# A change to a kernel

A Trainium2 kernel in raw Bass. Each change is traced through the code before it is run; then its result is given, and at the end why.

## The inputs

From the reference program:

~~~python
D_MODEL = 1024
BATCH = 1
SEQ = 512
DEPTH = 2
DEC_BATCH = 1
DEC_SEQ = 32
PAST_LEN = 1024
CHUNK = 64
N_MIXERS = 2
N_SB_LAYERS = (DEPTH + N_MIXERS - 1) // N_MIXERS
N_RW_LAYERS = DEPTH // N_MIXERS
SB_HEADS = 16
SB_HEAD_DIM = D_MODEL // SB_HEADS
Q_BLOCK = 128
RW_HEAD_DIM = 64
RW_HEADS = D_MODEL // RW_HEAD_DIM
RW_DECAY_LORA = max(32, int(round(1.8 * D_MODEL ** 0.5 / 32)) * 32)
RW_AAA_LORA = max(32, int(round(1.8 * D_MODEL ** 0.5 / 32)) * 32)
RW_MV_LORA = max(32, int(round(1.3 * D_MODEL ** 0.5 / 32)) * 32)
RW_GATE_LORA = max(32, int(round(0.6 * D_MODEL ** 0.8 / 32)) * 32)
RW_GN_EPS = 64e-5
N_MEM = 256
XA_HEADS = 4
XA_HEAD_DIM = D_MODEL // XA_HEADS
FFN_HIDDEN = ((8 * D_MODEL // 3 + 255) // 256) * 256
NORM_EPS = 1e-6
kernel_name = 'hybrid_stickbreak_rwkv7_stream'
~~~

The reference program's inputs, by name, type and shape:

~~~text
x_prompt: float32 [1, 512, 1024]
x_sample: float32 [1, 32, 1024]
mem_prompt: float32 [1, 256, 1024]
cache_sb_k: float32 [1, 1, 1024, 16, 64]
cache_sb_v: float32 [1, 1, 1024, 16, 64]
state_rwkv_wkv: float32 [1, 1, 16, 64, 64]
state_rwkv_shift: float32 [1, 1, 1024]
cache_mem_k: float32 [2, 1, 256, 4, 256]
cache_mem_v: float32 [2, 1, 256, 4, 256]
norm_mix: float32 [2, 1024]
norm_xattn: float32 [2, 1024]
norm_ffn: float32 [2, 1024]
norm_mem: float32 [2, 1024]
norm_final: float32 [1024]
sb_w_qkv: float32 [1, 1024, 3072]
sb_w_o: float32 [1, 1024, 1024]
rw_mu: float32 [1, 6, 1024]
rw_w_r: float32 [1, 1024, 1024]
rw_w_k: float32 [1, 1024, 1024]
rw_w_v: float32 [1, 1024, 1024]
rw_w_o: float32 [1, 1024, 1024]
rw_w0: float32 [1, 1024]
rw_w1: float32 [1, 1024, 64]
rw_w2: float32 [1, 64, 1024]
rw_a0: float32 [1, 1024]
rw_a1: float32 [1, 1024, 64]
rw_a2: float32 [1, 64, 1024]
rw_v0: float32 [0, 1024]
rw_v1: float32 [0, 1024, 32]
rw_v2: float32 [0, 32, 1024]
rw_g1: float32 [1, 1024, 160]
rw_g2: float32 [1, 160, 1024]
rw_k_k: float32 [1, 1024]
rw_k_a: float32 [1, 1024]
rw_r_k: float32 [1, 16, 64]
rw_lnx_w: float32 [1, 1024]
rw_lnx_b: float32 [1, 1024]
xa_w_q: float32 [2, 1024, 1024]
xa_w_kv: float32 [2, 1024, 2048]
xa_w_o: float32 [2, 1024, 1024]
ffn_w_gate_up: float32 [2, 1024, 5632]
ffn_w_down: float32 [2, 2816, 1024]
~~~

## The kernel

This version passes the check below. Parts that the changes do not touch are left out, as marked.

~~~python
from contextlib import ExitStack, contextmanager
import numpy as np
import concourse.bass as bass
from concourse import mybir
F32 = mybir.dt.float32
F32R = mybir.dt.float32r
I32 = mybir.dt.int32
BF16 = mybir.dt.bfloat16
ALU = mybir.AluOpType
ACT = mybir.ActivationFunctionType
AX_X = mybir.AxisListType.X
P = 128
D = 1024
KT = D // P
SEQ = 512
DEC = 32
T = SEQ + DEC
HALF = T // 2
PAST = 1024
NMEM = 256
HD = 64
PAIRS = D // P
XH = 4
# ... lines 24 to 29 left out
REGION = KT * T
# ... lines 31 to 35 left out
AHEAD = 2
SEMS_KEPT = 60
PRIMED = 1
# ... lines 39 to 41 left out
class Job:
    def __init__(self, n, kt, src, moving=None, parts=None, kp=P, m=lambda u: P, slot=lambda u: u,
# ... lines 44 to 47 left out
        self.bank = lambda q: 2 * q
# ... lines 49 to 62 left out
def done(c, job, u, it=0):
    return c.unit_done[u % RING], it * job.rounds + (job.base + u // RING + 1)
def out_of(c, job, u, it=0):
# ... lines 66 to 72 left out
class Parts:
    def __init__(self, c, high, low, k=KT, t=T, high_at=0):
        self.high = c.region(high, k, t, high_at, F32R)
        self.full, self.low = c.region(low, k, t), c.region(low, k, t, dtype=F32R)
class Core:
    def __init__(self, nc, ctx, ins, outs):
        self.nc, self.ctx, self.ins, self.outs = nc, ctx, ins, outs
        self.base = self.base_of(nc)
        ctx.enter_context(nc.sbuf_tensor("arena", [P, 10 * REGION], F32))
        self.views = {}
        self.ring, self.ring_r = self.aliased("weight_ring", [P, RING, UNIT_KT, P])
        self.high, self.high_r = self.aliased("weights_high", [P, 2, UNIT_KT, P])
        self.psum = ctx.enter_context(nc.psum_tensor("psum", [P, 8, 512], F32))
# ... lines 86 to 94 left out
        for sem in self.slot_emptied:
# ... lines 96 to 105 left out
    def sem(self, name, primed=False):
        self.stage_sems.append(self.nc.alloc_semaphore(f"{name}_{self.stages}"))
        if primed:
            self.nc.sync.sem_inc(self.stage_sems[-1], PRIMED)
        return self.stage_sems[-1]
# ... lines 111 to 122 left out
    def tile(self, name, shape, dtype=F32):
        return self.ctx.enter_context(self.nc.sbuf_tensor(name, shape, dtype))
# ... lines 125 to 136 left out
def take_low(c, low, full, high):
    return c.nc.vector.tensor_tensor(low, full, high.bitcast(F32), ALU.subtract)
# ... lines 139 to 155 left out
def multiply_unit(c, pe, job, it, u, x_ready=None, beside=None):
# ... lines 157 to 167 left out
        high, low = c.high_r[:, s % 2], c.ring_r[:, s]
# ... lines 169 to 191 left out
def split_unit(c, dve, job, it, u):
    s, n = u % RING, job.kt(u)
    full, low, high = c.ring[:, s, 0:n, :], c.ring_r[:, s, 0:n, :], c.high_r[:, s % 2, 0:n, :]
# ... lines 195 to 228 left out
class Split:
    def __init__(self, c, name, full, high, low):
        self.c, self.full, self.high_part, self.low_part = c, full, high, low
        self.high, self.low = c.sem(name + "_high"), c.sem(name + "_low")
# ... lines 233 to 248 left out
class Follow:
    def __init__(self, c, name, x, job, closing, gain=None, high=None, low=None):
        self.c, self.x, self.job, self.closing = c, x, job, closing
        self.gain, self.high_part, self.low_part = gain, high, low
        self.sq = [c.flat(9, T, at=i * T) for i in range(2)]
        self.total, self.inv, self.root = (c.flat(9, T, at=i * T) for i in (3, 4, 5))
        self.squared, self.totalled = c.sem(name + "_squared"), c.sem(name + "_totalled")
        self.high, self.low = c.sem(name + "_high"), c.sem(name + "_low")
        self.summed, self.meaned, self.inverted = (c.sem(name + x) for x in ("_summed", "_meaned", "_inverted"))
    def inverse(self):
        return self.inv.rearrange("p (a b) -> p a b", a=2)
    def add(self, dve, k):
        u, it = self.closing(k)
# ... lines 262 to 272 left out
    def take_low(self, dve, k):
        dve.wait_ge(self.high, k + 1)
        self.c.nc.vector.scalar_tensor_tensor(out=self.low_part[:, k, :], in0=self.x[:, k, :], scalar=self.gain[:, k:k + 1],
                                              in1=self.high_part[:, k, :].bitcast(F32), op0=ALU.mult, op1=ALU.subtract).then_inc(self.low, 1)
# ... lines 277 to 288 left out
    def take_root(self, act):
        nc, c = self.c.nc, self.c
        act.wait_ge(self.summed, 1)
        nc.scalar.activation(self.root.rearrange("p (a b) -> p a b", a=2), c.psum[:, 6:8, 0:HALF], ACT.Ln, scale=1.0 / D,
                             bias=c.eps[:, 0:1]).then_inc(self.meaned, 1)
        act.wait_ge(self.meaned, 1)
        nc.scalar.activation(self.inv, self.root, ACT.Exp, scale=-0.5).then_inc(self.inverted, 1)
class Norm:
    def __init__(self, c, name, x, gain, parts, tokens=T):
# ... lines 298 to 303 left out
        self.high, self.low = c.sem(name + "_high"), c.sem(name + "_low")
        self.meaned, self.rooted, self.inverted = (c.sem(name + x) for x in ("_meaned", "_rooted", "_inverted"))
    def inverse(self):
# ... lines 307 to 345 left out
def project(c, job, nxt, by_vector, by_scalar, beside=None, norm=None, by_pool=None, starts=None):
# ... lines 347 to 355 left out
        def _(sp):
            stream_weights(c, sp, job, nxt)
        @block.tensor
        def _(pe):
            if norm:
                norm.tensor(pe)
            multiply_units(c, pe, job, norm)
        if by_pool:
            @block.gpsimd
            def _(pool):
                by_pool(pool)
# ... lines 367 to 394 left out
def scaled_to(c, dst, norm, scale=1.0):
# ... lines 396 to 414 left out
class Selects:
    def __init__(self, c, name):
        self.nc, self.done, self.steps = c.nc, c.sem(name), 0
# ... lines 418 to 430 left out
def constants(c, rows, vectors):
    nc = c.nc
    c.ident = c.tile("ident", [P, P])
# ... lines 434 to 442 left out
        def _(act):
            rows.load(act)
        @block.sync
        def _(sp):
            vectors.load(sp, 0, 7)
        @block.gpsimd
        def _(pool):
            for t, v in ((c.ident, 1.0), (c.ones, 1.0), (c.later, -1.0)):
                sel.fill(pool, t, v)
            for i, value in enumerate((EPS, GN_EPS)):
                sel.step(pool, nc.gpsimd.memset(c.eps[:, i:i + 1], value))
            sel.keep(pool, c.ident[:], [[-1, P]], ALU.is_equal, 0, 1)
            sel.keep(pool, c.later[:], [[-1, P]], ALU.is_ge, 0, 1)
        @block.vector
        def _(dve):
            dve.wait_ge(sel.done, sel.steps)
            nc.vector.tensor_copy(c.ident_bf[:], c.ident[:]).then_inc(cast, 1)
            nc.vector.tensor_scalar(c.later_r[:], c.later[:], HD ** 0.5, None, ALU.mult).then_inc(cast, 1)
            nc.vector.tensor_scalar(c.neg_ones_r[:], c.ones[:], -HD ** 0.5, None, ALU.mult).then_inc(cast, 1)
            nc.vector.tensor_scalar(c.barred[:], c.later[:], float(2 ** 100), None, ALU.mult).then_inc(cast, 1)
            dve.wait_ge(cast, 4)
# ... lines 464 to 493 left out
class Vectors:
    def __init__(self, c):
        self.c = c
        self.stack = [c.flat(5, P), c.flat(5, P, at=P)[0:56, :]]
        self.landed, self.turned, self.copied = c.nc.alloc_semaphore("vectors_landed"), c.sem("vectors_turned"), c.sem("vectors_copied")
# ... lines 499 to 511 left out
    def turn(self, pe, bank):
        c = self.c
        pe.wait_ge(self.landed, 16 * len(self.loads))
        c.nc.tensor.transpose(c.psum[:, bank, 0:P], self.stack[0], c.ident[:])
        c.nc.tensor.transpose(c.psum[:, bank, P:P + 56], self.stack[1], c.ident[0:56, 0:56]).then_inc(self.turned, 1)
    def copy(self, dve, bank):
        dve.wait_ge(self.turned, 1)
        self.c.nc.vector.tensor_copy(self.c.columns[:], self.c.psum[:, bank, 0:P + 56]).then_inc(self.copied, 1)
class Rows:
    def __init__(self, c, sources, stage, x, junk, stats, diag, inv, high, low):
        self.c, self.sources, self.stage, self.x, self.junk = c, sources, stage, x, junk
        self.total, self.root, self.inv_rows = (stats[:, 8 * i:8 * i + len(sources)] for i in range(3))
        self.diag, self.inv, self.high_part, self.low_part = diag, inv, high, low
        self.landed = [c.nc.alloc_semaphore(f"x_rows_landed{m}") for m in range(len(sources))]
        self.turned, self.copied, self.high, self.low = (c.sem("x_" + n) for n in ("turned", "copied", "high", "low"))
        self.squared, self.rooted, self.inverted, self.spread, self.summed, self.ready = (
            c.sem("x_" + n) for n in ("squared", "rooted", "inverted", "diagonal", "inverse_spread", "inverse_ready"))
        self.fills = [(m, k) for m in range(len(sources)) for k in (0, 4)]
    def inverse(self):
# ... lines 531 to 534 left out
    def bank(self, i):
        return self.c.psum[:, 2 + i % 6, :]
    def turn(self, pe, i):
# ... lines 538 to 545 left out
    def copy(self, dve, i):
        m, k = self.fills[i]
        w = self.sources[m].shape[0]
        dve.wait_ge(self.turned, i + 1)
        self.c.nc.vector.tensor_copy(self.x[:, k:k + 4, m * P:m * P + w],
                                     self.bank(i).rearrange("p (j t) -> p j t", j=4)[:, :, 0:w]).then_inc(self.copied, 1)
# ... lines 552 to 560 left out
    def take_low(self, dve, gain, k):
        dve.wait_ge(self.high, k + 1)
        self.c.nc.vector.scalar_tensor_tensor(out=self.low_part[:, k, :], in0=self.x[:, k, :], scalar=gain[:, k:k + 1],
                                              in1=self.high_part[:, k, :].bitcast(F32), op0=ALU.mult, op1=ALU.subtract).then_inc(self.low, 1)
# ... lines 565 to 567 left out
        nc.scalar.activation(self.root, self.total, ACT.Ln, scale=1.0 / D, bias=self.c.eps[:, 0:1]).then_inc(self.rooted, 1)
        act.wait_ge(self.rooted, 1)
        nc.scalar.activation(self.inv_rows, self.root, ACT.Exp, scale=-0.5).then_inc(self.inverted, 1)
# ... lines 571 to 595 left out
def project_qkv(c, job, nxt, x_rows, vectors, qkv, k_rows, v_rows, k_new, v_new, by_pool, past_loads, k_stored, v_stored):
# ... lines 597 to 599 left out
    rows_turned, rows_copied, cleared = c.sem("qkv_rows_turned"), c.sem("qkv_rows_copied"), c.sem("new_rows_cleared")
# ... lines 601 to 603 left out
    def bank(f):
        return c.psum[:, 6 + f % 2, :]
    nc.scalar.preload_act_table_set("natural_log_exp_and_others")
    with c.stage() as block:
# ... lines 608 to 618 left out
        def _(pe):
            def turn(f):
# ... lines 621 to 642 left out
        def _(pool):
            nc.gpsimd.memset(x_rows.total[:, KEY_TILES:], 0.0).then_inc(cleared, 1)
            pool.wait_ge(cleared, 1)
            nc.gpsimd.memset(v_new, 0.0).then_inc(cleared, 1)
            x_rows.make_diagonals(pool)
            by_pool(pool)
# ... lines 649 to 691 left out
class Past:
    def __init__(self, c, k_at, v_at):
        self.c = c
        self.k, self.v = ([t.rearrange("p (t n) -> p t n", t=PAST_TILES) for t in at] for at in (k_at, v_at))
        self.k_landed, self.v_landed = ([c.nc.alloc_semaphore(f"past_{x}_landed{i}") for i in range(2)] for x in "kv")
# ... lines 697 to 702 left out
def stick_breaking(c, q, k, v_rows, v_new, past, o, spaces, v_stored, nxt):
# ... lines 704 to 706 left out
    def part(n, dtypes=(F32,)):
# ... lines 708 to 728 left out
    heads = [slice(0, HD), slice(HD, P)]
# ... lines 730 to 733 left out
    scored = {x: c.sem("scored_" + x) for x in ("x", "y", "s")}
# ... lines 735 to 738 left out
    o_done, o_copied, so_done, so_copied = c.sem("o_done"), c.sem("o_copied"), c.sem("sample_o_done"), c.sem("sample_o_copied")
    with c.stage() as block:
# ... lines 741 to 751 left out
        def _(pool):
            nc.gpsimd.memset(q_new, 0.0).then_inc(cleared, 1)
            pool.wait_ge(cleared, 1)
            for h, r in enumerate(heads):
                nc.gpsimd.tensor_copy(q_new[r, :, h * DEC:(h + 1) * DEC], q[r, :, SEQ:T]).then_inc(queries_padded, 1)
        @block.tensor
        def _(pe):
            mm = nc.tensor.matmul
# ... lines 760 to 941 left out
        def _(act):
            def exp(u, p):
                act.wait_ge(capped[u], p + 1)
                nc.scalar.activation(es[p % 2][u], es[p % 2][u], ACT.Exp, scale=HD ** -0.5).then_inc(exp_taken[u], 1)
# ... lines 946 to 992 left out
class Memory:
    def __init__(self, c, name, source, gain, rows, junk, stats, high, low):
        self.c, self.source, self.gain, self.rows, self.junk = c, source, gain, rows, junk
        self.total, self.root, self.inv = (stats[:, 2 * i:2 * i + 2] for i in range(3))
        self.high_part, self.low_part = high, low
        self.landed, self.squared, self.rooted, self.inverted, self.scaled, self.turned, self.high, self.low = (
            c.sem(name + x) for x in ("_landed", "_squared", "_rooted", "_inverted", "_scaled", "_turned", "_high", "_low"))
# ... lines 1000 to 1009 left out
        nc.scalar.activation(self.root, self.total, ACT.Ln, scale=1.0 / D, bias=self.c.eps[:, 0:1]).then_inc(self.rooted, 1)
        act.wait_ge(self.rooted, 1)
        nc.scalar.activation(self.inv, self.root, ACT.Exp, scale=-0.5).then_inc(self.inverted, 1)
# ... lines 1013 to 1015 left out
    def tile(self, k):
        return self.c.psum[:, 6 + k // 2 % 2, (k % 2) * NMEM:(k % 2 + 1) * NMEM]
    def turn(self, pe, g):
# ... lines 1019 to 1030 left out
    def take_low(self, dve, g):
        dve.wait_ge(self.high, 2 * g + 2)
        for k in (2 * g, 2 * g + 1):
            self.c.nc.vector.scalar_tensor_tensor(out=self.low_part[:, k, :], in0=self.tile(k), scalar=self.gain[:, k:k + 1],
                                                  in1=self.high_part[:, k, :].bitcast(F32), op0=ALU.mult, op1=ALU.subtract).then_inc(self.low, 1)
def mix_and_query(c, name, layer, o, kv, xq, nxt, mem, norm, kv_out, kv_rows, q_out, cached, s_kt, stored, split=None):
# ... lines 1037 to 1039 left out
    cached_landed, rows_turned, rows_copied = c.sem(name + "_cached_landed"), c.sem(name + "_rows_turned"), c.sem(name + "_rows_copied")
    cached_turned, cached_copied = c.sem(name + "_cached_turned"), c.sem(name + "_cached_copied")
    MT = NMEM // P
    with c.stage() as block:
        @block.sync
        def _(sp):
            stream_weights(c, sp, o, xq)
            stream_weights(c, sp, xq, kv)
            stream_weights(c, sp, kv, nxt)
        @block.tensor
        def _(pe):
            def turn_rows(i):
                pe.wait_ge(*out_of(c, kv, 4 * i + 3))
                if i == 0:
                    pe.wait_ge(cached_copied, 4)
                else:
                    pe.wait_ge(rows_copied, MT * i)
# ... lines 1057 to 1087 left out
        def _(pool):
            norm.pool(pool)
        @block.vector
        def _(dve):
            if split:
                split.vector(dve)
            for u in range(o.per):
# ... lines 1095 to 1101 left out
                if 2 <= u <= 5:
                    mem.take_low(dve, u - 2)
            norm.take_low(dve, KT - 1)
            for u in range(xq.per):
                dve.wait_ge(*done(c, xq, u))
                if u + AHEAD < xq.per:
                    split_unit(c, dve, xq, 0, u + AHEAD)
                else:
                    split_unit(c, dve, kv, 0, u + AHEAD - xq.per)
                if u == 0:
                    dve.wait_ge(norm.inverted, 1)
                nc.vector.scalar_tensor_tensor(out=halves(q_out[:, u:u + 1, :]), in0=psum_of(c, xq, u), scalar=(D // XH) ** -0.5,
                                               in1=norm.inverse(), op0=ALU.mult, op1=ALU.mult).then_inc(c.slot_emptied[xq.slot(u)], 1)
            for u in range(kv.per - AHEAD):
                dve.wait_ge(*done(c, kv, u))
                split_unit(c, dve, kv, 0, u + AHEAD)
        @block.scalar
        def _(act):
            def copy_rows(i):
                for m in range(MT):
                    act.wait_ge(rows_turned, MT * i + m + 1)
                    nc.scalar.copy(kv_rows[:, m, 4 * i * P:4 * (i + 1) * P], c.psum[:, 6 + m, :]).then_inc(rows_copied, 1)
# ... lines 1124 to 1137 left out
            for g in range(4):
                act.wait_ge(cached_turned, g + 1)
                nc.scalar.copy(s_kt[:, 2 * g:2 * g + 2, :], c.psum[:, 6 + g % 2, :].rearrange("p (j n) -> p j n", j=2)).then_inc(cached_copied, 1)
            for u in range(kv.per):
                act.wait_ge(*done(c, kv, u))
                nc.scalar.copy(kv_out[:, u, :], psum_of(c, kv, u)).then_inc(c.slot_emptied[kv.slot(u)], 1)
                if u in (7, 11, 15):
                    copy_rows(u // 4 - 1)
            copy_rows(3)
            act.wait_ge(rows_copied, 4 * MT)
            for i, out in enumerate(("prompt_mem_k", "prompt_mem_v")):
                act.dma_start(c.outs[out][layer, 0].rearrange("(m p) h d -> p m (h d)", p=P), kv_rows[:, :, i * D:(i + 1) * D]).then_inc(stored, 16)
def cross_attention(c, name, q, kv, kv_rows, s_kt, s_v, o, scratch, rows_stored, nxt):
    nc = c.nc
# ... lines 1152 to 1157 stand in the diff
        for w in spaces:
            if w[2] >= n:
                ap = c.flat(w[0], n, at=w[1])
                w[1] += n
# ... lines 1162 to 1299 stand in the diff
        job.begin(c)
    silu_taken, multiplied, high, low, scaled = (c.sem(name + x) for x in (
        "_silu_taken", "_multiplied", "_hidden_high", "_hidden_low", "_scaled"))
    down.ready = {0: (low, 8), 1: (low, 15), 2: (low, FT)}
    def two(ap):
        return ap.rearrange("p (a b) -> p a b", a=2)
    def gate(it, i):
        nc.vector.wait_ge(*done(c, up, 2 * i, it))
        nc.vector.tensor_tensor(two(gated[:, i, :]), c.psum[:, 4 * i:4 * i + 2, 0:HALF], norm.inverse(),
                                ALU.mult).then_inc(c.slot_emptied[2 * i], 1)
    def multiply(it, i):
        full, tile_high, tile_low = (t[:, bass.ds(it * 2 + i, 1), :] for t in (hidden.full, hidden.high, hidden.low))
        nc.vector.wait_ge(*done(c, up, 2 * i + 1, it))
        nc.vector.tensor_tensor(halves(full), c.psum[:, 4 * i + 2:4 * i + 4, 0:HALF], norm.inverse(),
# ... lines 1314 to 1320 left out
        take_low(c, tile_low, full, tile_high).then_inc(low, 1)
    with c.stage() as block:
        @block.sync
        def _(sp):
            stream_weights(c, sp, o, up)
            stream_weights(c, sp, up, down)
            stream_weights(c, sp, down, nxt)
        @block.tensor
        def _(pe):
# ... lines 1330 to 1339 left out
            with pe.Fori(1, up.iters) as it:
                for u in range(RING):
                    multiply_unit(c, pe, up, it, u)
            with pe.Fori(0, down.iters) as it:
# ... lines 1344 to 1347 left out
        def _(pool):
            norm.pool(pool)
            tail.pool(pool)
# ... lines 1351 to 1365 left out
        def _(dve):
# ... lines 1367 to 1376 left out
            dve.wait_ge(norm.inverted, 1)
# ... lines 1378 to 1403 left out
            dve.wait_ge(tail.inverted, 1)
            for k in range(KT):
                nc.vector.scalar_tensor_tensor(out=out[:, k, :], in0=tail.x[:, k, :], scalar=tail.gain[:, k:k + 1], in1=tail.inv,
                                               op0=ALU.mult, op1=ALU.mult).then_inc(scaled, 1)
            dve.wait_ge(scaled, KT)
class Mix:
    def __init__(self, c, name, h, xx, m, parts):
        self.c, self.h, self.xx, self.m, self.parts = c, h, xx, m, parts
        self.mixed, self.high, self.low = c.sem(name + "_mixed"), c.sem(name + "_high"), c.sem(name + "_low")
# ... lines 1413 to 1419 left out
    def take_low(self, dve, k):
        dve.wait_ge(self.high, k + 1)
        take_low(self.c, self.parts.low[:, k, :], self.parts.full[:, k, :], self.parts.high[:, k, :]).then_inc(self.low, 1)
def time_mix(c, r, k, v, h, xx, mixed, parts, A, B, R, K, V, bonus, gate_low):
# ... lines 1424 to 1442 left out
    lanes = [slice(0, HD), slice(HD, P)]
# ... lines 1444 to 1449 left out
    with c.stage() as block:
# ... lines 1451 to 1539 left out
        def _(dve):
# ... lines 1541 to 1591 left out
            def keys(p):
# ... lines 1593 to 1617 left out
            def weigh(p):
                dve.wait_ge(s["bonus_summed"], p + 1)
                dve.wait_ge(*out_of(c, v, p))
                dve.wait_ge(s["a_done"], p + 1)
                nc.vector.tensor_tensor(halves(bonus[:, p:p + 1, :]), c.psum[:, 6:8, 0:HALF], halves(V[:, p:p + 1, :]), ALU.mult).then_inc(s["bonus_done"], 1)
# ... lines 1623 to 1720 left out
class Quad:
    def __init__(self, take, q):
# ... lines 1723 to 1733 left out
        self.turned, self.x = take(L), take(L)
        self.w, self.u = take(L), take(L)
        self.state, self.faded = [take(L), take(L)], take(L)
def wkv(c, spaces, A, B, R, K, V, y, stored):
    nc = c.nc
    chunks = 1 + SEQ // L
    last = chunks - 1
# ... lines 1741 to 1767 left out
    def bank(q, b, n=L):
        return c.psum[:, 4 * q + b, 0:4 * n].rearrange("p (j n) -> p j n", j=4)
# ... lines 1770 to 1776 left out
    wide = c.flat(1, 6 * REGION).rearrange("p (r n) -> p r n", r=6)
# ... lines 1778 to 1784 left out
    with c.stage() as block:
        @block.sync
        def _(sp):
            sp.dma_start(rows_in.rearrange("i k (h j) -> i k h j", h=2), state_in).then_inc(landed, 16)
            for g in range(2):
                sp.wait_ge(final_copied, 2 * g + 2)
                sp.dma_start(state_out[g], rows_out[g].rearrange("i k (h j) -> i k h j", h=2)).then_inc(stored, 16)
# ... lines 1792 to 1938 left out
        def _(pe):
            mm, tr = nc.tensor.matmul, nc.tensor.transpose
# ... lines 1941 to 1946 left out
            def turn(dst, src):
                return four(dst, src, lambda j: c.ident64)
# ... lines 1949 to 1952 left out
            for i in range(chunks):
# ... lines 1954 to 1960 left out
                def scores(dst, lhs, z):
# ... lines 1962 to 2076 left out
class GroupNorm:
    def __init__(self, c, y, bonus, gate_low, gate_w, parts):
# ... lines 2079 to 2081 left out
        self.high, self.low = c.sem("gn_high"), c.sem("gn_low")
# ... lines 2083 to 2121 left out
    def bias(self, act, p):
# ... lines 2123 to 2130 left out
        nc.scalar.activation(inv, inv, ACT.Exp, scale=-0.5).then_inc(self.inverted, 1)
# ... lines 2132 to 2134 left out
    def scale(self, dve, p):
# ... lines 2136 to 2145 left out
    def take_low(self, dve, p):
        dve.wait_ge(self.high, p + 1)
        take_low(self.c, self.parts.low[:, p, :], self.parts.full[:, p, :], self.parts.high[:, p, :]).then_inc(self.low, 1)
def gate_and_query(c, name, layer, o, kv, xq, nxt, gn, mem, norm, kv_out, kv_rows, q_out, cached, s_kt, stored, states_stored):
# ... lines 2150 to 2152 left out
    cached_landed, rows_turned, rows_copied = c.sem(name + "_cached_landed"), c.sem(name + "_rows_turned"), c.sem(name + "_rows_copied")
    cached_turned, cached_copied = c.sem(name + "_cached_turned"), c.sem(name + "_cached_copied")
    MT = NMEM // P
    with c.stage() as block:
        @block.sync
        def _(sp):
            mem.load(sp)
            gn.load(sp)
            for u in range(RING):
                load_unit(c, sp, kv, 0, u)
            stream_weights(c, sp, kv, o)
            stream_weights(c, sp, o, xq)
            stream_weights(c, sp, xq, nxt)
# ... lines 2166 to 2221 left out
        def _(pool):
            norm.pool(pool)
        @block.vector
        def _(dve):
# ... lines 2226 to 2250 left out
            for u in range(xq.per):
# ... lines 2252 to 2254 left out
                if u == 0:
                    dve.wait_ge(norm.inverted, 1)
                nc.vector.scalar_tensor_tensor(out=halves(q_out[:, u:u + 1, :]), in0=psum_of(c, xq, u), scalar=(D // XH) ** -0.5,
                                               in1=norm.inverse(), op0=ALU.mult, op1=ALU.mult).then_inc(c.slot_emptied[xq.slot(u)], 1)
        @block.scalar
        def _(act):
            def keep(j):
                act.wait_ge(*done(c, kv, j))
                nc.scalar.copy(kv_out[:, j, :], psum_of(c, kv, j)).then_inc(c.slot_emptied[kv.slot(j)], 1)
            def copy_rows(i):
                for m in range(MT):
                    act.wait_ge(rows_turned, MT * i + m + 1)
                    nc.scalar.copy(kv_rows[:, m, 4 * i * P:4 * (i + 1) * P], c.psum[:, 6 + m, :]).then_inc(rows_copied, 1)
# ... lines 2268 to 2294 left out
            act.wait_ge(rows_copied, 4 * MT)
            for i, out in enumerate(("prompt_mem_k", "prompt_mem_v")):
                act.dma_start(c.outs[out][layer, 0].rearrange("(m p) h d -> p m (h d)", p=P), kv_rows[:, :, i * D:(i + 1) * D]).then_inc(stored, 16)
# ... lines 2298 to 2302 left out
            for g in range(4):
                act.wait_ge(cached_turned, g + 1)
                nc.scalar.copy(s_kt[:, 2 * g:2 * g + 2, :], c.psum[:, 6 + g % 2, :].rearrange("p (j n) -> p j n", j=2)).then_inc(cached_copied, 1)
def store_rows(c, name, x, stage, groups):
    nc = c.nc
    turned, copied, stored = c.sem(name + "_turned"), c.sem(name + "_copied"), c.sem(name + "_stored")
    steps = [(g, k) for g in range(len(groups)) for k in range(0, KT, 4)]
    with c.stage() as block:
        @block.tensor
        def _(pe):
            for i, (g, k) in enumerate(steps):
                t0, n, _ = groups[g]
                if i >= 4:
                    pe.wait_ge(copied, i - 3)
                for j in range(4):
                    last = nc.tensor.transpose(c.psum[0:n, i % 4, j * P:(j + 1) * P], x[:, k + j, t0:t0 + n], c.ident[:])
                last.then_inc(turned, 1)
        @block.vector
        def _(dve):
            for i, (g, k) in enumerate(steps):
                n = groups[g][1]
                dve.wait_ge(turned, i + 1)
                nc.vector.tensor_copy(stage[0:n, g, k * P:(k + 4) * P], c.psum[0:n, i % 4, :]).then_inc(copied, 1)
        @block.sync
        def _(sp):
            for g, (_, n, out) in enumerate(groups):
                sp.wait_ge(copied, 2 * g + 2)
                sp.dma_start(out, stage[0:n, g, :]).then_inc(stored, 16)
            sp.wait_ge(stored, 16 * len(groups))
def build(nc, ins, outs):
    with ExitStack() as ctx:
        c = Core(nc, ctx, ins, outs)
        x, h = c.region(0), c.region(1)
        h_parts, o_parts = Parts(c, 8, 1), Parts(c, 5, 1)
        xo_parts = Parts(c, 5, 2)
        xq_parts = [(c.region(2, dtype=F32R), c.region(r, dtype=F32R)) for r in (7, 5)]
        mem_parts = [[c.region(r, t=NMEM, at=i * KT * NMEM, dtype=F32R) for i in range(2)] for r in (8, 5)]
        ff_high, ff_low = c.region(8, dtype=F32R), c.region(1, dtype=F32R)
        qkv = c.region(2, k=3 * KT)
        xqs = [c.region(5), c.region(1)]
        hidden = Parts(c, 5, 2, k=FT)
# ... lines 2344 to 2350 stand in the diff
        w_qkv = ins["sb_w_qkv"][0]
        def square_job(w, high, low):
            return Job(KT, KT, columns(w), parts=lambda u: (high, low), per=KT, slot=lambda u: u % 3)
        def kv_job(layer):
            return Job(2 * KT, KT, columns(ins["xa_w_kv"][layer]), parts=lambda u: mem_parts[layer], tokens=NMEM,
                       per=2 * KT, slot=lambda u: u % (3 - layer))
        def up_job(layer):
            w = ins["ffn_w_gate_up"][layer].rearrange("(k p) m -> p k m", p=P)
            return Job(2 * FT, KT, lambda it, u: w[:, :, bass.ds(it * (2 * P) + (u // 2) * P + (u % 2) * FF, P)],
                       parts=lambda u: (ff_high, ff_low))
        def down_job(layer):
            w = ins["ffn_w_down"][layer].rearrange("(k p) m -> p k m", p=P)
            cuts = [0, 8, 15, FT]
            def part(u):
                return tuple(t[:, cuts[u % 3]:cuts[u % 3 + 1], :] for t in (hidden.high, hidden.low))
            return Job(3 * KT, lambda u: cuts[u % 3 + 1] - cuts[u % 3],
                       lambda it, u: w[:, cuts[u % 3]:cuts[u % 3 + 1], bass.ds(it * (4 * P) + (u // 3) * P, P)],
                       parts=part, slot=lambda u: u // 3, opens=lambda u: u % 3 == 0,
                       closes=lambda u: u % 3 == 2, per=3 * RING)
        qkv_job = Job(3 * KT, KT, lambda it, u: w_qkv.rearrange("(k p) m -> p k m", p=P)[:, :, (u * P + D) % (3 * D):(u * P + D) % (3 * D) + P],
# ... lines 2371 to 2375 left out
        for layer in range(DEPTH):
            layer_jobs.append(dict(
                kv=kv_job(layer), xq=square_job(ins["xa_w_q"][layer], *xq_parts[layer]),
                xo=square_job(ins["xa_w_o"][layer], xo_parts.high, xo_parts.low), up=up_job(layer), down=down_job(layer)))
        gate_low = c.flat(9, 2 * T).rearrange("p (k t) -> p k t", k=2)
        x_rows = Rows(c, [ins["x_prompt"][0].rearrange("(m p) d -> m p d", p=P)[m] for m in range(SEQ // P)] + [ins["x_sample"][0]],
                      c.flat(2, 5 * D).rearrange("p (m d) -> p m d", m=5), x, c.flat(9, D), c.flat(9, 24, at=D),
                      c.flat(9, 5 * P, at=D + 32).rearrange("p (m t) -> p m t", m=5), c.flat(9, T, at=2 * D), h_parts.high, h_parts.low)
        vectors = Vectors(c)
        constants(c, x_rows, vectors)
        layer_jobs[1]["kv"].bank = lambda q: q
# ... lines 2387 to 2392 left out
        def attend_memory(layer, o_job, split, nxt, gain, gn=None):
            jobs = layer_jobs[layer]
            n = f"xa{layer}"
            s_k, s_v = (ins[name][layer, 0].rearrange("m h d -> m (h d)") for name in ("cache_mem_k", "cache_mem_v"))
            mem = Memory(c, n + "_mem", ins["mem_prompt"][0], c.vec["norm_mem"][:, layer * KT:], mem_rows, junk, mem_stats, *mem_parts[layer])
            norm = Follow(c, n + "_norm", x, o_job, last_of, c.vec["norm_xattn"][:, layer * KT:], *xq_parts[layer])
            cached = [(s_k, s_rows[layer][0]), (s_v, s_rows[layer][1])]
            kv, rows, xq = kvs[layer], kv_rows[layer], xqs[layer]
# ... lines 2401 to 2445 left out
def kernel(**inputs):
# ... lines 2447 to 2452 left out
    for name in _INS:
        a = _np.ascontiguousarray(inputs[name])
        arrays[f"in_{name}_dram"] = a
        ins[name] = nc.dram_tensor(f"in_{name}_dram", a.shape, _mybir.dt.from_np(a.dtype), kind="ExternalInput").ap()
    for name, shape in _OUTS:
        outs[name] = nc.dram_tensor(f"out_{name}_dram", shape, _mybir.dt.float32, kind="ExternalOutput").ap()
# ... lines 2459 to 2461 left out
~~~

## The check

Each version is built for the chip and then run in the instruction-level simulator with its race detector on. The run must end, and the outputs must be finite and agree with the reference within bounds. A version can fail by a data race, a semaphore race, a deadlock, NaN or inf, wrong values, a read of memory that it has not written, or a refusal by the build. The simulator fills memory that was never written with NaN and refuses most reads of bytes that still belong to an earlier tile. The race detector takes semaphore waits and drains, with what follows from them, as order. Queue order serves between TensorE's matmuls and transposes, except in the row-tile case below; on another engine it does not order a compute instruction's write after an earlier compute instruction's read, whatever the distance. It also counts as data races, when nothing orders them, two engines on one PSUM bank and 32-partition quadrant, reads included; two matmuls from different row tiles of one tiling mode into one bank and quadrant; and two Pool instructions in which different Q7 cores both read or both write the same 16 partitions, the cores being counted from each operand's start partition. A wait on an engine's compute instruction covers its earlier compute instructions. Most reads of SBUF or PSUM bytes last written under another tensor's name are refused, padding included.

## Change 1, to the kernel above

~~~diff
--- before.py
+++ after.py
@@ -1152,6 +1152,7 @@
     nxt.begin(c)
     MT = NMEM // P
     QT = SEQ // P
+    SETS = 3
     spaces = [list(w) for w in scratch]
     def part(*shape):
         n = int(np.prod(shape))
@@ -1162,138 +1163,187 @@
                 w[2] -= n
                 return ap if len(shape) == 1 else ap.rearrange("p (a b) -> p a b", a=shape[0])
         raise AssertionError("no space")
-    class Head:
-        def __init__(self, g):
-            self.q, self.v, self.s_v = part(2, T), part(MT, 2 * P), part(MT, 2 * P)
-            self.prob, self.prob_s = part(QT, NMEM), part(NMEM)[0:DEC, :]
-            self.prob_t, self.prob_ts = part(MT, SEQ), part(MT, DEC)
-            self.neg_max, self.total, self.inverse = part(QT + 1), part(QT + 1), part(QT + 1)
-            bank = [c.psum[:, 4 * g + b, :] for b in range(4)]
-            self.z = c.psum[:, 4 * g:4 * g + 2, :].rearrange("p b (i n) -> p (b i) n", i=2)
-            self.wide = bank[0:2]
-            self.z_s = bank[2][0:DEC, 0:NMEM]
-            self.turned_s, self.o_s = bank[3][:, 0:MT * DEC], bank[3][:, MT * DEC:MT * DEC + 2 * DEC]
-            self.sems = {}
-            for x in ("q_staged", "v_staged", "s_v_staged", "scored", "maxed", "maxed_s", "exped", "exped_s", "inverted",
-                      "scaled", "turned", "copied", "turned_s", "copied_s", "o_taken", "o_s_taken"):
-                self.sems[x] = c.sem(f"{name}_{x}{g}")
-            for x in ("scored_s", "weighed", "weighed_s", "o_copied", "o_s_copied"):
-                self.sems[x] = c.sem(f"{name}_{x}{g}", primed=True)
-    heads = [Head(g) for g in range(2)]
-    def tile(t, it, g, e):
-        return t[:, bass.ds(it * 4 + (2 * g + e), 1), 0:SEQ].rearrange("p o t -> p (o t)")
-    def tiles_s(t, it, g):
-        return t[:, bass.ds(it * 4 + 2 * g, 2), SEQ:T]
-    def out_s(hd):
-        return hd.o_s.rearrange("p (e t) -> p e t", e=2)
-    def s(x, g):
-        return heads[g].sems[x]
+    prob, prob_t = [part(QT, NMEM) for _ in range(SETS)], [part(MT, SEQ) for _ in range(SETS)]
+    neg_max, total, inverse = (part(XH, QT) for _ in range(3))
+    prob_s, prob_ts, rows_s = part(NMEM), part(MT, P), part(NMEM)
+    stats_s = part(3)
+    neg_max_s, total_s, inverse_s = (stats_s[:, i:i + 1] for i in range(3))
+    lanes = [slice(g * DEC, (g + 1) * DEC) for g in range(XH)]
+    scored, maxed, exped, inverted, scaled, turned, first_copied, second_copied, weighed, o_high, o_low = (c.sem(f"{name}_{x}") for x in (
+        "scored", "maxed", "exped", "inverted", "scaled", "turned", "first_copied", "second_copied", "weighed", "o_high", "o_low"))
+    scored_s, maxed_s, exped_s, inverted_s, scaled_s, turned_s, copied_s, weighed_s, rows_s_copied, o_s_turned, o_s_high, o_s_low = (
+        c.sem(f"{name}_{x}_sample") for x in (
+            "scored", "maxed", "exped", "inverted", "scaled", "turned", "copied", "weighed", "rows_copied", "o_turned", "o_high", "o_low"))
+    def bank(g, b):
+        return c.psum[:, 2 * (g % SETS) + b, :]
+    def scores(g):
+        return c.psum[:, 2 * (g % SETS):2 * (g % SETS) + 2, :].rearrange("p b (i n) -> p (b i) n", i=2)
+    def sample_tiles(t, e):
+        return t[:, e::2, SEQ:T]
+    def sample_out(e):
+        return c.psum[:, 6, e * P:(e + 1) * P].rearrange("p (g t) -> p g t", g=XH)
     with c.stage() as block:
         @block.sync
         def _(sp):
             sp.wait_ge(rows_stored, 32)
-        @block.gpsimd
-        def _(pool):
-            with pool.Fori(0, XH // 2) as it:
-                for g, hd in enumerate(heads):
-                    pool.wait_ge(s("scored_s", g), it + PRIMED)
-                    nc.gpsimd.tensor_copy(hd.q, q[:, bass.ds(it * 4 + 2 * g, 2), :]).then_inc(s("q_staged", g), 1)
-                for g, hd in enumerate(heads):
-                    pool.wait_ge(s("weighed", g), it * 2 + PRIMED)
-                    nc.gpsimd.tensor_copy(hd.v, kv_rows[:, :, bass.ds(it * 4 * P + (D + 2 * g * P), 2 * P)]).then_inc(s("v_staged", g), 1)
-                    pool.wait_ge(s("weighed_s", g), it + PRIMED)
-                    nc.gpsimd.tensor_copy(hd.s_v, s_v[:, :, bass.ds(it * 4 * P + 2 * g * P, 2 * P)]).then_inc(s("s_v_staged", g), 1)
         @block.tensor
         def _(pe):
-            with pe.Fori(0, XH // 2) as it:
-                def keys(t, g, kk):
-                    return t[:, bass.ds(it * 4 + (2 * g + kk), 1), :].rearrange("p o n -> p (o n)")
-                for g, hd in enumerate(heads):
-                    pe.wait_ge(s("q_staged", g), it + 1)
-                    pe.wait_ge(s("o_copied", g), it * 2 + PRIMED)
+            mm, tr = nc.tensor.matmul, nc.tensor.transpose
+            def score(g):
+                if g >= SETS:
+                    pe.wait_ge(o_low, 2 * (g - SETS) + 2)
+                for i in range(QT):
+                    for kk in range(2):
+                        last = mm(scores(g)[:, i, :], q[:, 2 * g + kk, i * P:(i + 1) * P], kv[:, 2 * g + kk, :],
+                                  start=kk == 0 and i % 2 == 0, stop=kk == 1, skip_group_check=True)
+                    if i % 2:
+                        last.then_inc(scored, 1)
+            def score_sample():
+                for kk in range(2):
+                    for g, r in enumerate(lanes):
+                        last = mm(c.psum[r, 6, 0:NMEM], q[:, 2 * g + kk, SEQ:T], s_kt[:, 2 * g + kk, :], start=kk == 0, stop=kk == 1,
+                                  skip_group_check=True)
+                last.then_inc(scored_s, 1)
+            def turn(g):
+                pe.wait_ge(scaled, QT * (g + 1))
+                for m in range(MT):
                     for i in range(QT):
-                        for kk in range(2):
-                            last = nc.tensor.matmul(hd.z[:, i, :], hd.q[:, kk, i * P:(i + 1) * P], keys(kv, g, kk),
-                                                    start=kk == 0 and i % 2 == 0, stop=kk == 1, skip_group_check=True)
-                    last.then_inc(s("scored", g), 1)
-                    for kk in range(2):
-                        last = nc.tensor.matmul(hd.z_s, hd.q[:, kk, SEQ:T], keys(s_kt, g, kk), start=kk == 0, stop=kk == 1)
-                    last.then_inc(s("scored_s", g), 1)
-                for g, hd in enumerate(heads):
-                    pe.wait_ge(s("o_s_copied", g), it + PRIMED)
-                    pe.wait_ge(s("scaled", g), it * (QT + 1) + QT + 1)
+                        last = tr(bank(g, m)[:, i * P:(i + 1) * P], prob[g % SETS][:, i, m * P:(m + 1) * P], c.ident[:])
+                    last.then_inc(turned, 1)
+            def turn_sample():
+                pe.wait_ge(scaled_s, 1)
+                for m in range(MT):
+                    last = tr(c.psum[:, 6, m * P:(m + 1) * P], prob_s[:, m * P:(m + 1) * P], c.ident[:])
+                last.then_inc(turned_s, 1)
+            def weigh(g):
+                pe.wait_ge(first_copied, g + 1)
+                pe.wait_ge(second_copied, g + 1)
+                for e in range(2):
                     for m in range(MT):
-                        for i in range(QT):
-                            last = nc.tensor.transpose(hd.wide[m][:, i * P:(i + 1) * P], hd.prob[:, i, m * P:(m + 1) * P], c.ident[:])
-                        last.then_inc(s("turned", g), 1)
-                    for m in range(MT):
-                        last = nc.tensor.transpose(hd.turned_s[:, m * DEC:(m + 1) * DEC], hd.prob_s[:, m * P:(m + 1) * P], c.ident[0:DEC, 0:DEC])
-                    last.then_inc(s("turned_s", g), 1)
-                for g, hd in enumerate(heads):
-                    pe.wait_ge(s("copied", g), it * 2 + 2)
-                    pe.wait_ge(s("v_staged", g), it + 1)
-                    for e in range(2):
-                        for m in range(MT):
-                            last = nc.tensor.matmul(hd.wide[e], hd.v[:, m, e * P:(e + 1) * P], hd.prob_t[:, m, :],
-                                                    start=m == 0, stop=m == MT - 1)
-                        last.then_inc(s("weighed", g), 1)
-                    pe.wait_ge(s("copied_s", g), it + 1)
-                    pe.wait_ge(s("s_v_staged", g), it + 1)
-                    for e in range(2):
-                        for m in range(MT):
-                            last = nc.tensor.matmul(hd.o_s[:, e * DEC:(e + 1) * DEC], hd.s_v[:, m, e * P:(e + 1) * P], hd.prob_ts[:, m, :],
-                                                    start=m == 0 and e == 0, stop=m == MT - 1, skip_group_check=True)
-                    last.then_inc(s("weighed_s", g), 1)
+                        last = mm(bank(g, e), kv_rows[:, m, D + (2 * g + e) * P:D + (2 * g + e + 1) * P], prob_t[g % SETS][:, m, :],
+                                  start=m == 0, stop=m == MT - 1)
+                    last.then_inc(weighed, 1)
+            def weigh_sample():
+                pe.wait_ge(copied_s, 1)
+                for m in range(MT):
+                    for g, r in enumerate(lanes):
+                        last = mm(c.psum[r, 7, 0:NMEM], prob_ts[:, m, r], s_v[:, m, 2 * g * P:2 * (g + 1) * P], start=m == 0, stop=m == MT - 1,
+                                  skip_group_check=True)
+                last.then_inc(weighed_s, 1)
+            def turn_out_sample():
+                pe.wait_ge(rows_s_copied, 1)
+                for e in range(2):
+                    last = tr(c.psum[:, 6, e * P:(e + 1) * P], rows_s[:, e * P:(e + 1) * P], c.ident[:])
+                last.then_inc(o_s_turned, 1)
+            score(0)
+            score(1)
+            score_sample()
+            score(2)
+            turn(0)
+            turn(1)
+            weigh(0)
+            turn_sample()
+            weigh(1)
+            score(3)
+            turn(2)
+            weigh_sample()
+            weigh(2)
+            turn_out_sample()
+            turn(3)
+            weigh(3)
         @block.vector
         def _(dve):
-            for u in range(AHEAD):
-                split_unit(c, dve, nxt, 0, u)
-            with dve.Fori(0, XH // 2) as it:
-                for g, hd in enumerate(heads):
-                    dve.wait_ge(s("scored", g), it + 1)
-                    nc.vector.tensor_reduce(hd.neg_max[:, 0:QT], hd.z, AX_X, ALU.max, negate=True).then_inc(s("maxed", g), 1)
-                    dve.wait_ge(s("scored_s", g), it + 1 + PRIMED)
-                    nc.vector.tensor_reduce(hd.neg_max[0:DEC, QT:QT + 1], hd.z_s, AX_X, ALU.max, negate=True).then_inc(s("maxed_s", g), 1)
-                for g, hd in enumerate(heads):
-                    dve.wait_ge(s("exped", g), it * QT + QT)
-                    nc.vector.reciprocal(hd.inverse[:, 0:QT], hd.total[:, 0:QT]).then_inc(s("inverted", g), 1)
-                    dve.wait_ge(s("exped_s", g), it + 1)
-                    nc.vector.reciprocal(hd.inverse[0:DEC, QT:QT + 1], hd.total[0:DEC, QT:QT + 1]).then_inc(s("inverted", g), 1)
-                    dve.wait_ge(s("inverted", g), it * 2 + 2)
-                    for i in range(QT):
-                        nc.vector.tensor_scalar(hd.prob[:, i, :], hd.prob[:, i, :], hd.inverse[:, i:i + 1], None, ALU.mult).then_inc(s("scaled", g), 1)
-                    nc.vector.tensor_scalar(hd.prob_s, hd.prob_s, hd.inverse[0:DEC, QT:QT + 1], None, ALU.mult).then_inc(s("scaled", g), 1)
-                for g, hd in enumerate(heads):
-                    dve.wait_ge(s("turned", g), it * 2 + 1)
-                    nc.vector.tensor_copy(hd.prob_t[:, 0, :], hd.wide[0]).then_inc(s("copied", g), 1)
-                for g, hd in enumerate(heads):
-                    for e in range(2):
-                        dve.wait_ge(s("o_taken", g), it * 2 + e + 1)
-                        take_low(c, tile(o.low, it, g, e), hd.wide[e], tile(o.high, it, g, e)).then_inc(s("o_copied", g), 1)
-                    dve.wait_ge(s("o_s_taken", g), it + 1)
-                    take_low(c, tiles_s(o.low, it, g), out_s(hd), tiles_s(o.high, it, g)).then_inc(s("o_s_copied", g), 1)
+            def peak(g, h):
+                dve.wait_ge(scored, 2 * g + h + 1)
+                nc.vector.tensor_reduce(neg_max[:, g, 2 * h:2 * h + 2], scores(g)[:, 2 * h:2 * h + 2, :], AX_X, ALU.max, negate=True).then_inc(maxed, 1)
+            def scale(g):
+                dve.wait_ge(exped, QT * (g + 1))
+                nc.vector.reciprocal(inverse[:, g, :], total[:, g, :]).then_inc(inverted, 1)
+                dve.wait_ge(inverted, g + 1)
+                for i in range(QT):
+                    nc.vector.tensor_scalar(prob[g % SETS][:, i, :], prob[g % SETS][:, i, :], inverse[:, g, i:i + 1], None, ALU.mult).then_inc(scaled, 1)
+            def peak_sample():
+                dve.wait_ge(scored_s, 1)
+                nc.vector.tensor_reduce(neg_max_s, c.psum[:, 6, 0:NMEM], AX_X, ALU.max, negate=True).then_inc(maxed_s, 1)
+            def scale_sample():
+                dve.wait_ge(exped_s, 1)
+                nc.vector.reciprocal(inverse_s, total_s).then_inc(inverted_s, 1)
+                dve.wait_ge(inverted_s, 1)
+                nc.vector.tensor_scalar(prob_s, prob_s, inverse_s, None, ALU.mult).then_inc(scaled_s, 1)
+            def copy_first(g):
+                dve.wait_ge(turned, MT * g + 1)
+                nc.vector.tensor_copy(prob_t[g % SETS][:, 0, :], bank(g, 0)).then_inc(first_copied, 1)
+            def take_out(g, e):
+                dve.wait_ge(o_high, 2 * g + e + 1)
+                take_low(c, o.low[:, 2 * g + e, 0:SEQ], bank(g, e), o.high[:, 2 * g + e, 0:SEQ]).then_inc(o_low, 1)
+            peak(0, 0)
+            peak(0, 1)
+            split_unit(c, dve, nxt, 0, 0)
+            peak(1, 0)
+            peak(1, 1)
+            scale(0)
+            peak_sample()
+            peak(2, 0)
+            scale(1)
+            peak(2, 1)
+            copy_first(0)
+            copy_first(1)
+            scale_sample()
+            split_unit(c, dve, nxt, 0, 1)
+            scale(2)
+            take_out(0, 0)
+            take_out(0, 1)
+            take_out(1, 0)
+            take_out(1, 1)
+            peak(3, 0)
+            peak(3, 1)
+            copy_first(2)
+            dve.wait_ge(weighed_s, 1)
+            nc.vector.tensor_copy(rows_s, c.psum[:, 7, 0:NMEM]).then_inc(rows_s_copied, 1)
+            scale(3)
+            take_out(2, 0)
+            take_out(2, 1)
+            for e in range(2):
+                dve.wait_ge(o_s_high, e + 1)
+                take_low(c, sample_tiles(o.low, e), sample_out(e), sample_tiles(o.high, e)).then_inc(o_s_low, 1)
+            copy_first(3)
+            take_out(3, 0)
+            take_out(3, 1)
         @block.scalar
         def _(act):
-            with act.Fori(0, XH // 2) as it:
-                for g, hd in enumerate(heads):
-                    act.wait_ge(s("maxed", g), it + 1)
-                    for i in range(QT):
-                        nc.scalar.activation(hd.prob[:, i, :], hd.z[:, i, :], ACT.Exp, bias=hd.neg_max[:, i:i + 1],
-                                             accum_out=hd.total[:, i:i + 1]).then_inc(s("exped", g), 1)
-                    act.wait_ge(s("maxed_s", g), it + 1)
-                    nc.scalar.activation(hd.prob_s, hd.z_s, ACT.Exp, bias=hd.neg_max[0:DEC, QT:QT + 1],
-                                         accum_out=hd.total[0:DEC, QT:QT + 1]).then_inc(s("exped_s", g), 1)
-                for g, hd in enumerate(heads):
-                    act.wait_ge(s("turned", g), it * 2 + 2)
-                    nc.scalar.copy(hd.prob_t[:, 1, :], hd.wide[1]).then_inc(s("copied", g), 1)
-                    act.wait_ge(s("turned_s", g), it + 1)
-                    nc.scalar.copy(hd.prob_ts, hd.turned_s.rearrange("p (m t) -> p m t", m=MT)).then_inc(s("copied_s", g), 1)
-                for g, hd in enumerate(heads):
-                    for e in range(2):
-                        act.wait_ge(s("weighed", g), it * 2 + e + 1 + PRIMED)
-                        nc.scalar.activation(tile(o.high, it, g, e), hd.wide[e], ACT.Copy).then_inc(s("o_taken", g), 1)
-                    act.wait_ge(s("weighed_s", g), it + 1 + PRIMED)
-                    nc.scalar.activation(tiles_s(o.high, it, g), out_s(hd), ACT.Copy).then_inc(s("o_s_taken", g), 1)
+            def exp(g):
+                for i in range(QT):
+                    act.wait_ge(maxed, 2 * g + i // 2 + 1)
+                    nc.scalar.activation(prob[g % SETS][:, i, :], scores(g)[:, i, :], ACT.Exp, bias=neg_max[:, g, i:i + 1],
+                                         accum_out=total[:, g, i:i + 1]).then_inc(exped, 1)
+            def exp_sample():
+                act.wait_ge(maxed_s, 1)
+                nc.scalar.activation(prob_s, c.psum[:, 6, 0:NMEM], ACT.Exp, bias=neg_max_s, accum_out=total_s).then_inc(exped_s, 1)
+            def copy_second(g):
+                act.wait_ge(turned, MT * g + 2)
+                nc.scalar.copy(prob_t[g % SETS][:, 1, :], bank(g, 1)).then_inc(second_copied, 1)
+            def take_out(g):
+                for e in range(2):
+                    act.wait_ge(weighed, 2 * g + e + 1)
+                    nc.scalar.activation(o.high[:, 2 * g + e, 0:SEQ], bank(g, e), ACT.Copy).then_inc(o_high, 1)
+            exp(0)
+            exp(1)
+            exp_sample()
+            copy_second(0)
+            copy_second(1)
+            exp(2)
+            take_out(0)
+            act.wait_ge(turned_s, 1)
+            nc.scalar.copy(prob_ts, c.psum[:, 6, 0:NMEM].rearrange("p (m t) -> p m t", m=MT)).then_inc(copied_s, 1)
+            take_out(1)
+            exp(3)
+            copy_second(2)
+            take_out(2)
+            act.wait_ge(o_s_turned, 1)
+            for e in range(2):
+                nc.scalar.activation(sample_tiles(o.high, e), sample_out(e), ACT.Copy).then_inc(o_s_high, 1)
+            copy_second(3)
+            take_out(3)
 def feed_forward(c, name, o, up, down, nxt, norm, tail, hidden, gated, out):
     nc = c.nc
     for job in (up, down) + ((nxt,) if nxt else ()):
@@ -2344,7 +2394,7 @@
         kvs = [c.region(r, k=2 * KT, t=NMEM) for r in (3, 7)]
         kv_rows = [c.region(r, k=2, t=2 * D) for r in (4, 8)]
         s_rows = [[c.region(r, k=2, t=D, at=i * 2 * D) for i in range(2)] for r in (1, 3)]
-        scratch = [[(7, 0, 3 * REGION)], [(4, 0, REGION), (9, 0, REGION), (6, 0, 2 * D)]]
+        scratch = [[(7, 0, 2 * REGION)], [(4, 0, REGION), (9, 0, REGION), (6, 0, 2 * D)]]
         mem_rows, s_kt = c.region(6, k=2, t=D), c.region(6, t=NMEM, at=2 * D)
         junk, mem_stats = c.flat(9, D, at=6 * T), c.flat(9, 6, at=6 * T + D)
         gated = c.region(9, k=2, at=6 * T)
~~~

### Trace

1. Hunks, in order.
- `SETS = 3` is added.
- Class `Head` and its two-pass `Fori` loops go. New buffers: `prob`/`prob_t` ×3, `[XH, QT]` statistics, `prob_s`, `prob_ts`, `rows_s`, `stats_s`.
- Banks: head g uses 2*(g%3) and +1 (banks 0-5). The sample uses bank 6 (scores, turned probabilities, turned output) and bank 7 (output rows).
- Semaphores: 11 prompt and 13 sample ones, unprimed.
- The gpsimd staging block goes; `q`, `kv_rows` and `s_v` are read in place.
- PE, DVE and ACT bodies are unrolled over four heads.
- `split_unit(nxt, 1)` moves later.
- Layer 0 scratch shrinks from 3 to 2 regions starting at 7.

2. Space. 3×1024 + 3×1024 + 3×16 + 3×256 + 3 = 6963 floats. Layer 0 has 2×4352 = 8704. In layer 1, region 4 takes four 1024 blocks, region 9 takes two more, and the rest follows. Both close.

3. Does reading `q` in place survive the output writes? In layer 0, `xqs[0]` is region 5 and `xo_parts.high` is also region 5. `o.high[:, 2g+e, 0:SEQ]` overwrites the tile that `score(g)` read. ACT's write waits on `weighed` ≥ 2g+e+1, incremented by PE after `score(g)`, and heads write only their own tiles. `sample_tiles(o.high, e)` overwrites columns SEQ:T of all tiles, read only by `score_sample`; ACT waits on `o_s_turned`, later on PE. Closed.

4. Prompt scores. Each bank holds two i blocks. `start=kk == 0 and i % 2 == 0` clears the bank on i=0 and i=2. For i=1, kk=0 the bits of those columns are clear, so it overwrites, and kk=1 adds, as the Trainium skill's PSUM page describes. `scored` counts 1 after i=1 and 2 after i=3. `peak(0,0)` reads bank 0 after 1, while PE is on bank 1. `exp(0)` at i=0,1 waits on `maxed` ≥ 1 and reads bank 0 while DVE may read bank 1; i=2,3 wait on 2. Never one bank on two engines. Head 3: i=2 waits on `maxed` ≥ 8, given by `peak(3,1)`. Closed.

5. Turn, copy, weigh. `turn(0)` waits on `scaled` ≥ 4, which follows `exped` ≥ 4, so both readers of banks 0 and 1 have ended. DVE copies bank 0 at `turned` ≥ 1 while PE writes bank 1; ACT copies bank 1 at 2. `weigh(0)` waits on both copy semaphores. Its e=0 result goes to ACT, then through `o_high` ≥ 1 to DVE, on bank 0; ACT's e=1 is on bank 1. Different banks, closed.

6. Reuse of set 0 by head 3. `score(3)` waits on `o_low` ≥ 2, so banks 0 and 1 are emptied by DVE, and by ACT before it. `exp(3)` rewrites `prob[0]`, read by `turn(0)`, which precedes the `scored` ≥ 7 increment on PE. `copy_first(3)` and `copy_second(3)` rewrite `prob_t[0]`, last read by `weigh(0)`, before `turn(3)`. Closed.

7. Sample scores. Eight matmuls, two per quadrant, write quadrants at partitions 0, 32, 64 and 96 of bank 6, K=128, so they are column tiles and share one row tile. The start flag clears only the written quadrant. DVE reads on `scored_s`; ACT waits on `maxed_s`; `turn_sample` waits on `scaled_s`, behind `exped_s`. ACT copies bank 6 on `turned_s`, and `weigh_sample` waits on `copied_s`. `prob_ts[:, m, r]` is [128, 32] and `s_v` gives 256 columns into `psum[r, 7]`. Layout (g t) on partitions is consistent. All 128 partitions of `prob_s` and `rows_s` are written before they are read. Closed.

8. Sample output. `turn_out_sample` waits on `rows_s_copied`; the previous reader of bank 6, ACT's `prob_ts` copy, was covered by `copied_s`. Both transposes, e=0 in columns 0-127 and e=1 in columns 128-255, land in bank 6: `c.psum[:, 6, e * P:(e + 1) * P]`. One increment of `o_s_turned` follows.
ACT then runs two activations, each reading `sample_out(e)` with `.then_inc(o_s_high, 1)`, with no wait between them.
DVE runs `dve.wait_ge(o_s_high, e + 1)` and then `take_low(c, sample_tiles(o.low, e), sample_out(e), ...)`.
With numbers: after ACT e=0, `o_s_high` = 1. DVE e=0 passes and reads bank 6, columns 0-127, all four quadrants. ACT e=1 is free to read bank 6, columns 128-255, all four quadrants. Is there any order between them?
DVE e=0 waits only for value 1, so it does not follow ACT e=1. ACT e=1 waits on nothing from DVE; the only wait in front is `o_s_turned` ≥ 1. `o_s_low` is waited on nowhere in the printed stage. No order exists in either direction.
The Trainium skill's PSUM page says reads by ScalarE and VectorE of one bank and quadrant collide even at disjoint columns, and the check counts reads. DVE e=1 waits for 2 and is clean. Every other shared bank hands over as a whole (steps 4, 5, 7); this pair splits one bank between two halves without a matching order.

9. Could earlier waits hide it? DVE arrives after `take_out(2, 1)`, needing `o_high` ≥ 6, the ACT instruction just before the `o_s_turned` wait. That puts DVE behind ACT's head 2 work, not behind sample e=1. It stays open.

10. Deadlock. PE `score(3)` needs `o_low` 2; DVE gets there after `scale(2)`, which needs `exped` 12; ACT's `exp(2)` needs `maxed` 6, given by `peak(2,1)`. `weigh_sample` needs `copied_s`, which ACT does after `take_out(0)`. DVE's wait on `weighed_s` comes after `copy_first(2)`; PE reaches it after `turn(2)`, needing `scaled` 12, already given. `weigh(2)` needs `copy_second(2)` after `exp(3)`, whose `peak(3,1)` precedes it. `turn(3)` needs `scaled` 16, given by `scale(3)`. No cycle.

11. Operands. The pool block had been the only Pool work in the stage, and its waits left with it. Each DVE instruction takes one PSUM tensor at most. `split_unit` for units 0 and 1 uses different slots. Closed.

12. Weighing. Values, counts and space come out consistent. The one fault is the unordered pair on bank 6 in step 8: ACT's activation for e=1 against DVE's `take_low` for e=0, met first in layer 0's cross attention. It is unordered on every schedule, and the ready times make overlap likely. The forecast is a data race by PSUM bank conflict.

Verdict before the run: it fails with a data race (chance of passing: 4 in 100).

### Result

The version failed with a data race.

~~~text
PsumBankConflict: PSUM bank conflict (core 0): DVE READ(psum) and the earlier Activation READ(psum) both use PSUM bank 6, partitions 0-31, and nothing orders them: the earlier instruction is Activation instruction #324 and engine DVE is only synchronized with Activation instructions through #323.
Prior Instruction I-6023 : ACT Activation out=[dt.float32r@words_21760_4352_r_59_set+1056:[[4352, 128], [1088, 4], [1, 32]]] in=[dt.float32@psum_set+3200:[[4096, 128], [1, 128]], 0, 1, 0] func=ActivationFunctionType.Copy  update:S[xa0_o_high_sample_4]++1
Current Instruction I-5956 : DVE TensorTensor wait:S[xa0_o_high_sample_4]>=1 out=[dt.float32r@words_8704_4352_r_61_set+512:[[4352, 128], [1088, 4], [1, 32]]] in=[dt.float32@psum_set+3072:[[4096, 128], [1, 128]], dt.float32@words_21760_4352_r_59_set+512:[[4352, 128], [1088, 4], [1, 32]]] op=AluOpType.subtract  update:S[xa0_o_low_sample_4]++1
~~~

## Trying a fix

Step 8 found it. Activation #324 is ACT's e=1 read at `psum_set+3200`, bank 6 columns 128-255; the DVE TensorTensor at `+3072` is e=0, whose `o_s_high` wait of 1 reaches only #323. DVE has to wait for both activations before reading bank 6.

~~~diff
--- before.py
+++ after.py
@@ -1305,5 +1305,5 @@
             take_out(2, 1)
             for e in range(2):
-                dve.wait_ge(o_s_high, e + 1)
+                dve.wait_ge(o_s_high, 2)
                 take_low(c, sample_tiles(o.low, e), sample_out(e), sample_tiles(o.high, e)).then_inc(o_s_low, 1)
             copy_first(3)
~~~

With a count of 2, both `take_low` reads of bank 6 follow both ACT reads, so the pair is ordered in each layer. ACT gives both increments after `o_s_turned` alone, without needing a later DVE instruction, so no cycle arises. No buffer or other count changes. The prompt heads split their ACT and DVE reads by whole banks. What remains is a fault later in the run that this first race hid, such as in layer 1 or the values. Chance of passing: 91 in 100.

The patched version passed the check.

The pass confirms that the missing order on bank 6 was the fault reported and that no further one was behind it in the simulator; the patched version was not run on a chip. The patch cures the fault. It gives up only the overlap of DVE's e=0 `take_low` with ACT's e=1 activation, which is the collision itself. The second turn's wait for 2 repeats the first. The printed lines allow another mend, which was not run: turn the e=1 half into bank 7 and read it there. The last reader of bank 7, DVE's copy into `rows_s`, has ended when PE passes its wait on `rows_s_copied`, and each bank would then be handed from ACT to DVE as a whole.

## Why change 1 failed

The rule is the Trainium skill's PSUM page's: ScalarE and VectorE reads of one bank and quadrant collide at disjoint columns too. It was measured on trn2 with overlapping streams, giving an error notification and mostly wrong data for the readers. A chip would be harmed when the two reads overlap. The old code took a head's sample output in one activation, and DVE waited for it through `o_s_taken`.

The trace in hindsight. Step 8 decided it, naming the bank, the two column ranges and the missing order. Step 9 rightly kept it open: `o_high` 6 lies before the sample copies. Step 1 is false in one count: it gives 13 sample semaphores, and the code makes 12 (`scored_s` to `o_s_low`). Steps 4 and 5 hold: the prompt heads hand over by whole banks. The run of the patched version bears out the steps on reuse, deadlock and space in the simulator, not on a chip.

To carry over. When two column ranges of one PSUM bank, in the same 32-partition quadrant, are handed from one engine to another by a count per range, check that the first engine's access to the second range is also ordered against the second engine's access to the first range, since disjoint columns do not separate them.
